# A change to a kernel

A Trainium2 kernel in Tile. Each change is traced through the code before it is run; then its result is given, and at the end why.

## The inputs

From the reference program:

~~~python
D_MODEL = 1024
BATCH = 1
SEQ = 1024
DEPTH = 2
DEC_BATCH = 1
DEC_SEQ = 64
PAST_LEN = 512
CHUNK = 64
Q_BLOCK = 128
N_EVEN = (DEPTH + 1) // 2
N_ODD = DEPTH // 2
EPS = 1e-6
SB_HEADS = 8
SB_DIM = 64
SB_WIDTH = SB_HEADS * SB_DIM
HG_HEADS = 4
HG_DK = 128
HG_DV = 128
HG_KW = HG_HEADS * HG_DK
HG_VW = HG_HEADS * HG_DV
EVEN_SPLITS = (SB_WIDTH, 2 * SB_WIDTH, 3 * SB_WIDTH, 3 * SB_WIDTH + HG_KW,
               3 * SB_WIDTH + 2 * HG_KW, 3 * SB_WIDTH + 2 * HG_KW + HG_VW)
EVEN_IN = 3 * SB_WIDTH + 2 * HG_KW + 2 * HG_VW
EVEN_OUT = SB_WIDTH + HG_VW
LRU_WIDTH = D_MODEL
LRU_BLOCKS = 8
LRU_BLK = LRU_WIDTH // LRU_BLOCKS
CONV_W = 4
C_SCALE = 8.0
D_FF = -(-8 * D_MODEL // (3 * 256)) * 256
N_MOD = 6
kernel_name = "hybrid_stickbreak_hgrn2_rglru_stream_step"
f32 = jnp.float32
~~~

The reference program's inputs, by name, type and shape:

~~~text
x_prompt: float32 [1, 1024, 1024]
x_sample: float32 [1, 64, 1024]
cache_sb_k: float32 [1, 1, 512, 8, 64]
cache_sb_v: float32 [1, 1, 512, 8, 64]
state_hgrn: float32 [1, 1, 4, 128, 128]
state_conv: float32 [1, 1, 3, 1024]
state_lru: float32 [1, 1, 1024]
c_prompt: float32 [1, 1024]
c_sample: float32 [1, 1024]
norm_mix: float32 [2, 1024]
norm_ffn: float32 [2, 1024]
w_ada: float32 [2, 1024, 6144]
b_ada: float32 [2, 6144]
w_in_even: float32 [1, 1024, 3584]
w_out_even: float32 [1, 1024, 1024]
hg_gnorm: float32 [1, 512]
hg_lb_logits: float32 [3, 512]
w_in_odd: float32 [1, 1024, 2048]
conv_w: float32 [1, 4, 1024]
conv_b: float32 [1, 1024]
lru_wa: float32 [1, 8, 128, 128]
lru_ba: float32 [1, 1024]
lru_wx: float32 [1, 8, 128, 128]
lru_bx: float32 [1, 1024]
lru_lambda: float32 [1, 1024]
w_out_odd: float32 [1, 1024, 1024]
ffn_wg: float32 [2, 1024, 2816]
ffn_wu: float32 [2, 1024, 2816]
ffn_wd: float32 [2, 2816, 1024]
final_norm: float32 [1024]
~~~

## The kernel

This version passes the check below. Parts that the changes do not touch are left out, as marked.

~~~python
from contextlib import ExitStack
import numpy as np
import concourse.bass as bass
import concourse.tile as tile
from concourse import mybir
from concourse._compat import with_exitstack
F32 = mybir.dt.float32
F32R = mybir.dt.float32r
U8 = mybir.dt.uint8
AF = mybir.ActivationFunctionType
ALU = mybir.AluOpType
P = 128
NP_ = 1024
NS = 64
NT = NP_ + NS
KD = 8
FF = 22
EPS = 1e-6
CH = [(0, 384), (384, 384), (768, 320)]
RNG = [[(0, 384, 0)], [(384, 384, 0)], [(768, 256, 0), (1024, 64, 1)]]
LEVELS = (1, 2, 4, 8, 16, 32)
SOON = 4000
LATE = 4000
# ... lines 24 to 26 left out
def hybrid_encoder(ctx: ExitStack, tc: tile.TileContext, I, O):
    nc = tc.nc
    V, S, G, PE = nc.vector, nc.scalar, nc.gpsimd, nc.tensor
    dma = nc.sync.dma_start
    const = ctx.enter_context(tc.tile_pool(name="const", bufs=1))
    unit = ctx.enter_context(tc.tile_pool(name="unit", bufs=8))
    wp = ctx.enter_context(tc.tile_pool(name="wp", bufs=2))
    psum = ctx.enter_context(tc.tile_pool(name="psum", bufs=2, space=bass.MemoryType.PSUM))
    dram = ctx.enter_context(tc.tile_pool(name="dram", bufs=1, space=bass.MemoryType.DRAM))
    def phase_pool(name):
        return tc.tile_pool(name=name, bufs=1, reuse_waits="tile")
    def soon():
        return tc.high_priority(offset=SOON)
    def later():
        return tc.high_priority(offset=-LATE)
    def bank(tag):
        return psum.tile([P, 512], F32, name="ps_" + tag, tag=tag, bufs={"mm": 2, "z": 2, "t": 2, "o": 2}[tag])
    def u(tag, dt=F32, name=None):
        return unit.tile([P, NT], dt, name=name or "u" + tag, tag="u" + tag)
    def split(src, hi, lo, lo_eng=None):
        S.copy(hi, src)
        (lo_eng or G).tensor_sub(lo, src, hi.bitcast(F32))
    def raw_tile():
        return wp.tile([P, 1024], F32, name="w_raw", tag="w_raw")
    def load_w(src, pool=None, tag="w"):
        pool = pool or wp
        raw = raw_tile()
        dma(raw, src)
        hi = pool.tile([P, 1024], F32R, name="w_hi", tag=tag + "_hi", bufs=2)
        lo = pool.tile([P, 1024], F32R, name="w_lo", tag=tag + "_lo", bufs=2)
        with soon():
            split(raw, hi, lo)
        return hi, lo
    def passes(w, h, k):
        hi, lo = w
        return ((hi, h[0][k]), (hi, h[1][k]), (lo, h[0][k]))
    tick = []
    def gemm_chunk(w, h, consume, ci, ks):
        c0, n = CH[ci]
        ps = bank("mm")
# ... lines 67 to 74 left out
        if tick:
            tick[0]()
    def gemm(w, h, consume, ks=range(KD)):
        for ci in range(3):
            gemm_chunk(w, h, consume, ci, ks)
    def gemm_group(blocks, h):
        for ci in range(3):
            for w, consume in blocks:
                gemm_chunk(w, h, consume, ci, range(KD))
    vec = const.tile([P, V_END], F32, name="vec")
    c_sb = const.tile([P, KD, 2], F32, name="c_sb")
    ident = const.tile([P, P], F32, name="ident")
    masks = const.tile([P, 6, P], U8, name="masks")
    causal = const.tile([P, P], F32, name="causal")
    strict = const.tile([P, P], F32, name="strict")
    ones = const.tile([P, P], F32, name="ones")
    eps = const.tile([P, 1], F32, name="eps")
    sc = const.tile([P, KD, 2], F32, name="sc")
    mods = [const.tile([P, 48, 2], F32, name=f"mods{l}") for l in range(2)]
    scale = [[const.tile([P, KD, 2], F32, name=f"scale{l}{i}") for i in range(2)] for l in range(2)]
# ... lines 95 to 100 left out
    def load_consts():
        dma(ident, I["ident"])
        dma(causal, I["causal"])
        dma(strict, I["strict"])
        mraw = raw_tile()
        dma(mraw[:, :768], I["masks"])
        V.tensor_copy(masks.rearrange("p a b -> p (a b)"), mraw[:, :768])
    def mod(l, i):
        return mods[l][:, i * KD:(i + 1) * KD, :]
    def finish_mods(l, i, j0=0, j1=KD):
        m = mods[l][:, i * KD + j0:i * KD + j1, :]
        b = vec[:, V_BADA + l * 48 + i * KD + j0:V_BADA + l * 48 + i * KD + j1]
        V.tensor_add(m, m, b.unsqueeze(2).to_broadcast([P, j1 - j0, 2]))
        if i in (2, 5):
            V.tensor_scalar_add(m, m, 1.0)
        if i in (1, 4):
            w = i // 3
            g = vec[:, V_NORM + (2 * l + w) * KD + j0:V_NORM + (2 * l + w) * KD + j1]
            V.scalar_tensor_tensor(scale[l][w][:, j0:j1, :], m, 1.0, g.unsqueeze(2).to_broadcast([P, j1 - j0, 2]),
                                   ALU.add, ALU.mult)
    def mods_pe(t):
        raw = raw_tile()
        dma(raw, I["ada0"][t])
        ps = bank("o")
        for k in range(KD):
            PE.matmul(ps[:, :2], raw[:, k * P:(k + 1) * P], sc[:, k, :], start=(k == 0), stop=(k == KD - 1))
        V.tensor_copy(mods[0][:, t, :], ps[:, :2])
    def load_cbc(pool, tag, v0, k0, nk):
        t = pool.tile([P, 2, nk], F32, name="cbc", tag=tag)
        dma(t, I["cT2"][:, k0:k0 + nk].partition_broadcast(P))
        for v in range(2):
            sg = raw_tile()
            S.activation(sg[:, :nk], t[:, v, :], AF.Sigmoid)
            V.tensor_mul(t[:, v, :], t[:, v, :], sg[:, :nk])
        return t
    def mods_dve(dst, row, cb, junk, k0, nk):
        raw = raw_tile()
        dma(raw[:, :nk], I["adaT"][row][:, k0:k0 + nk])
        for v in range(2):
            V.scalar_tensor_tensor(junk(), raw[:, :nk], 1.0, cb[:, v, :], ALU.mult, ALU.mult,
                                   accum_out=dst[:, v:v + 1])
    def slots(pool, tag, bufs, n, per, width=384):
        box = []
        def get():
            i = len(box) % (n * per)
            if len(box) < n * per and i % per == 0:
                get.tiles.append(pool.tile([P, per, width], F32, name="ntmp", tag=tag, bufs=bufs))
            box.append(0)
            return get.tiles[i // per][:, i % per, :]
        get.tiles = []
        return get
    def norm_stats(ci, x, tmp, keep=None):
        c0, n = CH[ci]
        accs = [tmp()[:, :n], tmp()[:, :n]]
        for k in range(KD):
            xs = x[k][:, c0:c0 + n]
            e = 1 if k in (1, 4, 7) else 0
            if k < 2:
                S.activation(accs[e], xs, AF.Square)
            else:
                sq = tmp()[:, :n]
                S.activation(sq, xs, AF.Square)
                (G if e else V).tensor_add(accs[e], accs[e], sq)
        ps = bank("o")
        for e in range(2):
            PE.matmul(ps[:, :n], ones, accs[e], start=(e == 0), stop=(e == 1))
        rs = (keep or tmp)()[:, :n]
        S.activation(rs, ps[:, :n], AF.Sqrt, bias=eps, scale=1.0 / 1024)
        V.reciprocal(rs, rs)
        return rs
    def norm_apply(ci, k, x, rs, l, w, h, tmp):
        c0, n = CH[ci]
        v = tmp()[:, :n]
        V.tensor_mul(v, x[k][:, c0:c0 + n], rs)
        for r0, rn, b in RNG[ci]:
            o = r0 - c0
            V.tensor_scalar(v[:, o:o + rn], v[:, o:o + rn], scale[l][w][:, k, b:b + 1],
                            mods[l][:, (3 * w) * KD + k, b:b + 1], ALU.mult, ALU.add)
        split(v, h[0][k][:, c0:c0 + n], h[1][k][:, c0:c0 + n])
    def new_h(hi_tag, lo_tag):
        return [u(hi_tag, F32R, "h_hi") for _ in range(KD)], [u(lo_tag, F32R, "h_lo") for _ in range(KD)]
    def norm_into(l, w, hi_tag, lo_tag, x, tmp):
        box = []
        def after(ci):
            if not box:
                box.append(new_h(hi_tag, lo_tag))
            rs = norm_stats(ci, x, tmp)
            for k in range(KD):
                norm_apply(ci, k, x, rs, l, w, box[0], tmp)
        return box, after
    def project(ws, hs, x, gate, after=None):
        nk = len(ws)
        for ci, (c0, n) in enumerate(CH):
            for m in range(KD):
                ps = bank("z" if m % 2 else "t")
                i = 0
                for (whi, wlo), (hhi, hlo) in zip(ws, hs):
                    for a, b in ((whi, hhi), (whi, hlo), (wlo, hhi)):
                        PE.matmul(ps[:, :n], a[:, m * P:(m + 1) * P], b[:, c0:c0 + n],
                                  start=(i == 0), stop=(i == 3 * nk - 1))
                        i += 1
                with soon():
                    for r0, rn, b in RNG[ci]:
                        V.scalar_tensor_tensor(x[m][:, r0:r0 + rn], ps[:, r0 - c0:r0 - c0 + rn], gate[:, m, b:b + 1],
                                               x[m][:, r0:r0 + rn], ALU.mult, ALU.add)
            if after is not None:
                after(ci)
    def ffn(l, x, h, fp, after):
        pend = []
        def down(fs, aft=None):
            ws = [load_w(I["wd"][l, f], fp, "wd") for f, _ in fs]
            project(ws, [hh for _, hh in fs], x, mod(l, 5), aft)
        def gate_up(f, wx=None):
            sg = {}
            hid = [None, None]
            def gate_c(ci, c0, n, ps):
                sg[ci] = fp.tile([P, 384], F32, name="sg", bufs=6 if f < 2 else 6)
                S.activation(sg[ci][:, :n], ps, AF.Silu)
            def up_c(ci, c0, n, ps):
                if hid[0] is None:
                    hid[:] = [fp.tile([P, NT], F32R, name="hid_hi", bufs=3), fp.tile([P, NT], F32R, name="hid_lo", bufs=3)]
                t = sg[ci][:, :n]
                V.tensor_mul(t, t, ps)
                split(t, hid[0][:, c0:c0 + n], hid[1][:, c0:c0 + n], V)
            pool, tag = (fp, "wd") if wx else (None, "w")
            wg = load_w(I["wg"][l, f], pool, tag)
            wu = load_w(I["wu"][l, f], pool, tag)
            return [(wg, gate_c), (wu, up_c)], (f, hid)
        b0, p0 = gate_up(0)
        b1, p1 = gate_up(1, True)
        gemm_group(b0 + b1, h)
        pend += [p0, p1]
        for f in range(2, FF):
            blocks, p = gate_up(f)
            for w, consume in blocks:
                gemm(w, h, consume)
            pend.append(p)
            if len(pend) == 3:
                down(pend[:2])
                pend = pend[2:]
        down(pend, after)
    o_dram = dram.tile([KD, P, NT], F32, name="o_dram")
    wi = I["w_in_even"]
    with phase_pool("mix") as mp:
        def sm(shape, name, dt=F32):
            return mp.tile(shape, dt, name=name, tag="sm", bufs=3)
        ntmp = lambda: sm([P, 384], "ntmp")
        btmp = slots(mp, "W", 4, 3, 5)
        x = [u("A", name="x") for _ in range(KD)]
        for c0, n in CH:
            for k in range(KD):
                dma(x[k][:, c0:c0 + n], I["xT"][:, k, c0:c0 + n])
        rs = [norm_stats(ci, x, btmp, ntmp) for ci in range(3)]
        h = new_h("B", "C")
        first = [wi[4], wi[8]]
        ws = []
        banks = {}
        for k in range(KD):
            mods_pe(k)
            mods_pe(KD + k)
            finish_mods(0, 0, k, k + 1)
            finish_mods(0, 1, k, k + 1)
            for ci in range(3):
                norm_apply(ci, k, x, rs[ci], 0, 0, h, btmp)
            if k == 0:
                ws = [load_w(s_) for s_ in first]
                for bi in range(2):
                    for ci in range(3):
                        banks[bi, ci] = bank(("mm", "mm", "t", "z", "z", "t")[3 * bi + ci])
            for bi in range(2):
                for ci, (c0, n) in enumerate(CH):
                    for i, (a, b) in enumerate(passes(ws[bi], h, k)):
                        PE.matmul(banks[bi, ci][:, :n], a[:, k * P:(k + 1) * P], b[:, c0:c0 + n],
                                  start=(k == 0 and i == 0), stop=(k == KD - 1 and i == 2))
        load_consts()
        def copy_to(dst):
            def c(ci, c0, n, ps):
                S.copy(dst[:, c0:c0 + n], ps)
            return c
        def attn_in(pr):
            kf, vf, qf = (u("A", name=nm) for nm in ("kf", "vf", "qf"))
            if pr == 0:
                for bi, t in enumerate((kf, vf)):
                    for ci, (c0, n) in enumerate(CH):
                        copy_to(t)(ci, c0, n, banks[bi, ci][:, :n])
            else:
                gemm(load_w(wi[4 + pr]), h, copy_to(kf))
                gemm(load_w(wi[8 + pr]), h, copy_to(vf))
            gemm(load_w(wi[pr]), h, copy_to(qf))
            dma(O["kT"][:, pr, :], kf)
            dma(O["vT"][:, pr, :], vf)
            return kf, vf, qf
        def attn_prep(pr, hh, kf, vf, qf):
            r = 64 * hh
            ck = sm([P, 512], "ck")
            dma(ck[r:r + 64], I["ckT"][r:r + 64, pr, :])
            cv = sm([P, 4, 64], "cv")
            dma(cv, I["cv"][:, :, pr * P + r:pr * P + r + 64])
            ks = mp.tile([P, 1600], F32R, name="ks", tag="kv", bufs=3)
            for d0, src in ((0, kf[:, :1024]), (1024, ck), (1536, kf[:, 1024:])):
                d1 = d0 + src.shape[1]
                S.copy(ks[r:r + 64, d0:d1], src[r:r + 64])
                G.tensor_sub(ks[64 - r:128 - r, d0:d1], src[r:r + 64], ks[r:r + 64, d0:d1].bitcast(F32))
            vs = mp.tile([P, 13, 2, 64], F32R, name="vs", tag="kv", bufs=3)
            S.copy(vs[:, 8:12, 0, :], cv)
            G.tensor_sub(vs[:, 8:12, 1, :], cv, vs[:, 8:12, 0, :].bitcast(F32))
            for tg in range(3):
                ps = bank("t").rearrange("p (a b) -> p a b", a=4)
                nt = 4 if tg < 2 else 1
                rows = P if tg < 2 else 64
                for a in range(nt):
                    c0 = (tg * 4 + a) * P
                    PE.transpose(ps[:rows, a, :], vf[:, c0:c0 + rows], ident)
                d0 = tg * 4 if tg < 2 else 12
                src = ps[:rows, 0:nt, r:r + 64]
                S.copy(vs[:rows, d0:d0 + nt, 0, :], src)
                V.tensor_sub(vs[:rows, d0:d0 + nt, 1, :], src, vs[:rows, d0:d0 + nt, 0, :].bitcast(F32))
            return ks, vs
        def attn_w(r, g, qf, ks):
            q0 = 256 * g
            nq = 256 if g < 4 else 64
            M = P if g < 4 else 64
            qs = mp.tile([P, 2, 256], F32R, name="qs", tag="qs", bufs=3)
            for rr in (r, 64 - r):
                S.copy(qs[rr:rr + 64, 0, :nq], qf[r:r + 64, q0:q0 + nq])
            for rr in (r, 64 - r):
                G.tensor_sub(qs[rr:rr + 64, 1, :nq], qf[r:r + 64, q0:q0 + nq], qs[r:r + 64, 0, :nq].bitcast(F32))
            subs = []
            for s in range(2 if g < 4 else 1):
                nk = (2 * g + s + 1) * P if g < 4 else 576
                k0 = 0 if g < 4 else 1024
                W = mp.tile([P, 2, 1024], F32, name="W", tag="W", bufs=4)
                for b0 in range(0, nk, 512):
                    bn = min(512, nk - b0)
                    z = bank("z")
                    for j in range(2):
                        PE.matmul(z[:M, :bn], qs[:, j, s * P:s * P + M], ks[:, k0 + b0:k0 + b0 + bn],
                                  start=(j == 0), stop=(j == 1))
                    S.activation(W[:M, 0, b0:b0 + bn], z[:M, :bn], AF.Sigmoid, scale=-0.125)
                    S.activation(W[:M, 1, b0:b0 + bn], z[:M, :bn], AF.Sigmoid, scale=0.125)
                om, be = W[:M, 0, :], W[:M, 1, :]
                d = nk - M
                V.tensor_tensor_scan(om[:, d:nk][:, ::-1], om[:, d:nk][:, ::-1], causal[:M, :M][:, ::-1],
                                     1.0, ALU.mult, ALU.max)
                G.tensor_mul(be[:, d:nk], be[:, d:nk], strict[:M, :M])
                if d:
                    V.tensor_tensor_scan(om[:, 0:d][:, ::-1], om[:, 0:d][:, ::-1], om[:, 0:d][:, ::-1],
                                         om[:, d:d + 1], ALU.mult, ALU.bypass)
                V.tensor_mul(be[:, 0:nk - 1], be[:, 0:nk - 1], om[:, 1:nk])
                subs.append(be)
            return subs
        def attn_o(pr, r, g, subs, vs):
            q0 = 256 * g
            nq = 256 if g < 4 else 64
            po = bank("o")
            if g < 4:
                tiles = [(kt, 256 if kt <= 2 * g else 128) for kt in range(2 * g + 2)]
                for t0 in range(0, len(tiles), 2):
                    pt = bank("t")
                    off = 0
                    for kt, _ in tiles[t0:t0 + 2]:
                        for s in range(2):
                            if kt <= 2 * g + s:
                                PE.transpose(pt[:, off:off + P], subs[s][:, kt * P:(kt + 1) * P], ident)
                                off += P
                    wt = mp.tile([P, 2, 512], F32R, name="wt", tag="wt", bufs=2)
                    S.copy(wt[:, 0, :off], pt[:, :off])
                    V.tensor_sub(wt[:, 1, :off], pt[:, :off], wt[:, 0, :off].bitcast(F32))
                    off = 0
                    for kt, w_ in tiles[t0:t0 + 2]:
                        for j in range(2):
                            PE.matmul(po[:, 256 - w_:256], vs[:, kt].rearrange("p a b -> p (a b)"),
                                      wt[:, j, off:off + w_], start=(kt == 0 and j == 0),
                                      stop=(kt == 2 * g + 1 and j == 1), skip_group_check=True)
                        off += w_
            else:
                pt = bank("t")
                for kt in range(5):
                    kn = P if kt < 4 else 64
                    PE.transpose(pt[:kn, kt * 64:kt * 64 + 64], subs[0][:, kt * P:kt * P + kn], ident[:64, :64])
                wt = mp.tile([P, 2, 512], F32R, name="wt", tag="wt", bufs=2)
                for rows, a, b in ((P, 0, 256), (64, 256, 320)):
                    S.copy(wt[:rows, 0, a:b], pt[:rows, a:b])
                    V.tensor_sub(wt[:rows, 1, a:b], pt[:rows, a:b], wt[:rows, 0, a:b].bitcast(F32))
                for kt in range(5):
                    kn = P if kt < 4 else 64
                    for j in range(2):
                        PE.matmul(po[:, :64], vs[:kn, 8 + kt].rearrange("p a b -> p (a b)"),
                                  wt[:kn, j, kt * 64:kt * 64 + 64], start=(kt == 0 and j == 0),
                                  stop=(kt == 4 and j == 1))
            ot = sm([64, 2, 256], "ot")
            with soon():
                S.copy(ot[:, 0, :nq], po[64:128, :nq])
                V.tensor_add(ot[:, 1, :nq], po[0:64, :nq], ot[:, 0, :nq])
            dma(o_dram[pr, r:r + 64, q0:q0 + nq], ot[:, 1, :nq])
        lb = const.tile([P, 4], F32, name="lb")
        olb = const.tile([P, 4], F32, name="olb")
        def hgrn_consts():
            lg = vec[:, V_LB:V_LB + 12].rearrange("p (r h) -> p r h", r=3)
            mx = sm([P, 4], "mx")
            e3 = sm([P, 3, 4], "e3")
            V.tensor_max(mx, lg[:, 0, :], lg[:, 1, :])
            V.tensor_max(mx, mx, lg[:, 2, :])
            V.tensor_sub(e3, lg, mx.unsqueeze(1).to_broadcast([P, 3, 4]))
            S.activation(e3, e3, AF.Exp)
            V.tensor_add(mx, e3[:, 0, :], e3[:, 1, :])
            V.tensor_add(mx, mx, e3[:, 2, :])
            V.reciprocal(mx, mx)
            V.tensor_mul(lb, e3[:, 0, :], mx)
            V.tensor_scalar(olb, lb, -1.0, 1.0, ALU.mult, ALU.add)
        def hgrn_in(hd):
            def un(name):
                if hd % 2 == 0 or name == "hvT":
                    return u("A", name=name)
                return mp.tile([P, NT], F32, name=name, tag="W", bufs=4)
            Q, K, F, gt, vf = (un(nm) for nm in ("hQ", "hK", "hF", "hg", "hvT"))
            def q_c(ci, c0, n, ps):
                t = ntmp()[:, :n]
                S.activation(t, ps, AF.Sigmoid)
                V.scalar_tensor_tensor(Q[:, c0:c0 + n], ps, 128.0 ** -0.5, t, ALU.mult, ALU.mult)
            def f_c(ci, c0, n, ps):
                S.activation(F[:, c0:c0 + n], ps, AF.Sigmoid)
                V.tensor_scalar(F[:, c0:c0 + n], F[:, c0:c0 + n], olb[:, hd:hd + 1], lb[:, hd:hd + 1],
                                ALU.mult, ALU.add)
                V.tensor_scalar(K[:, c0:c0 + n], F[:, c0:c0 + n], -1.0, 1.0, ALU.mult, ALU.add)
            def g_c(ci, c0, n, ps):
                S.activation(gt[:, c0:c0 + n], ps, AF.Sigmoid)
                V.tensor_mul(gt[:, c0:c0 + n], gt[:, c0:c0 + n], ps)
            gemm(load_w(wi[16 + hd]), h, f_c)
            gemm(load_w(wi[12 + hd]), h, q_c)
            gemm(load_w(wi[20 + hd]), h, copy_to(vf))
            gemm(load_w(wi[24 + hd]), h, g_c)
            return Q, K, F, gt, vf
        def hgrn(hd, Q, K, F, gt, vf):
            vt = mp.tile([P, 9, P], F32, name="vt", tag="kv", bufs=3)
            A = mp.tile([P, 9, P], F32, name="A", tag="kv", bufs=3)
            def tok_major(dst, src):
                for tg in range(3):
                    ps = bank("t").rearrange("p (a b) -> p a b", a=4)
                    nt = 4 if tg < 2 else 1
                    rows = P if tg < 2 else 64
                    for a in range(nt):
                        c0 = (tg * 4 + a) * P
                        PE.transpose(ps[:rows, a, :], src[:, c0:c0 + rows], ident)
                    S.copy(dst[:rows, tg * 4:tg * 4 + nt, :], ps[:rows, :nt, :])
            tok_major(vt, vf)
            def level(mask):
                out = []
                for tg in range(3):
                    ps = bank("z" if tg % 2 == 0 else "t").rearrange("p (a b) -> p a b", a=4)
                    nt = 4 if tg < 2 else 1
                    L = P if tg < 2 else 64
                    for a in range(nt):
                        c0 = (tg * 4 + a) * P
                        PE.matmul(ps[:L, a, :L], K[:, c0:c0 + L], Q[:, c0:c0 + L], start=True, stop=True)
                    out.append((A[:L, tg * 4:tg * 4 + nt, :L], ps[:L, :nt, :L], L, nt))
                return mask, out
            def merge(mask, out):
                for dst, src, L, nt in out:
                    if mask is None:
                        V.tensor_mul(dst, src, ident[:L, :L].unsqueeze(1).to_broadcast([L, nt, L]))
                    else:
                        V.copy_predicated(dst, masks[:L, mask, :L].unsqueeze(1).to_broadcast([L, nt, L]), src)
# ... lines 464 to 488 left out
            kt = mp.tile([P, 9, P], F32, name="kt", tag="wt", bufs=2)
            tok_major(kt, K)
            St = mp.tile([P, 10, P], F32, name="St", tag="wt", bufs=2)
# ... lines 492 to 506 left out
            for tg in range(3):
                po = bank("z")
                nt = 4 if tg < 2 else 1
                L = P if tg < 2 else 64
                for a in range(nt):
                    n = tg * 4 + a
                    c0 = n * P
                    po_n = po[:, a * P:a * P + L]
                    PE.matmul(po_n, vt[:L, n, :], A[:L, n, :L], start=True, stop=(n == 0))
                    if n > 0:
                        PE.matmul(po_n, St[:, n - 1, :] if n < 8 else hs0, Q[:, c0:c0 + L],
                                  start=False, stop=True)
                w_ = nt * L
                c0 = tg * 512
                sq = sm([P, 512], "hsq")[:, :w_]
                S.activation(sq, po[:, :w_], AF.Square)
                pn = bank("o")
                PE.matmul(pn[:, :w_], ones, sq, start=True, stop=True)
                S.activation(sq, pn[:, :w_], AF.Sqrt, bias=eps, scale=1.0 / 128)
                V.reciprocal(sq, sq)
                V.tensor_mul(sq, sq, po[:, :w_])
                V.scalar_tensor_tensor(sq, sq, vec[:, V_GN + hd:V_GN + hd + 1], gt[:, c0:c0 + w_], ALU.mult, ALU.mult)
                dma(o_dram[4 + hd, :, c0:c0 + w_], sq)
        part = const.tile([P, 24, 2], F32, name="part")
        def ada_part(k):
            cb = load_cbc(mp, "cb", 0, 256 * k, 256)
            dst = part if k else mods[0][:, 16:40, :]
            for r_ in range(24):
                mods_dve(dst[:, r_, :], r_, cb, lambda: sm([P, 256], "junk", mybir.dt.bfloat16), 256 * k, 256)
            if k:
                V.tensor_add(mods[0][:, 16:40, :], mods[0][:, 16:40, :], part)
        ins = {0: attn_in(0)}
        pend = None
        prep = attn_prep(0, 0, *ins[0])
        for hd in range(8):
            pr, hh = divmod(hd, 2)
            ks, vs = prep
            for g in range(5):
                subs = attn_w(64 * hh, g, ins[pr][2], ks)
                if pend:
                    attn_o(*pend)
                pend = (pr, 64 * hh, g, subs, vs)
                if g == 0 and hh == 0:
                    with later():
                        if pr < 3:
                            ins[pr + 1] = attn_in(pr + 1)
                        else:
                            hgrn_consts()
                            h_in = hgrn_in(0)
                if g == 2 and hd < 7:
                    prep = attn_prep((hd + 1) // 2, 1 - hh, *ins[(hd + 1) // 2])
        attn_o(*pend)
        for hd in range(4):
            nxt = None
            if hd < 3:
                with later():
                    nxt = hgrn_in(hd + 1)
            with later():
                ada_part(hd)
            hgrn(hd, *h_in)
            h_in = nxt
        for i in (2, 3, 4):
            finish_mods(0, i)
        x = [u("B", name="x") for _ in range(KD)]
        for k in range(KD):
            dma(x[k], I["xT"][:, k, :])
        box, after = norm_into(0, 1, "A", "C", x, slots(mp, "kv", 3, 3, 4))
        for g in range(4):
            hs, ws = [], []
            for j in range(2):
                kt = 2 * g + j
                if g < 3:
                    hi, lo = (u("C" if g < 2 else "A", F32R, nm) for nm in ("o_hi", "o_lo"))
                else:
                    hi, lo = (mp.tile([P, NT], F32R, name=nm, tag="W", bufs=4) for nm in ("o_hi", "o_lo"))
                for c0, n in ((0, 512), (512, 512), (1024, 64)):
                    raw = sm([P, 512], "o_raw")[:, :n]
                    dma(raw, o_dram[kt, :, c0:c0 + n])
                    split(raw, hi[:, c0:c0 + n], lo[:, c0:c0 + n], V)
                hs.append((hi, lo))
                ws.append(load_w(I["w_out_even"][kt]))
            project(ws, hs, x, mod(0, 2), after if g == 3 else None)
    with phase_pool("ffn0") as fp:
        ntmp = lambda: fp.tile([P, 384], F32, name="ntmp", bufs=10)
        cb = load_cbc(fp, "cb", 0, 0, 1024)
        todo = [(0, 5, j) for j in range(KD)] + [(1, i, j) for i in range(6) for j in range(KD)]
        def ada_some(n):
            for _ in range(min(n, len(todo))):
                l, i, j = todo.pop(0)
                t = i * KD + j
                mods_dve(mods[l][:, t, :], l * 48 + t - 16, cb,
                         lambda: fp.tile([P, 1024], mybir.dt.bfloat16, name="junk", bufs=1), 0, 1024)
                if j == KD - 1:
                    finish_mods(l, i)
        ada_some(8)
        box2, after = norm_into(1, 0, "A", "C", x, ntmp)
        cnt = [0]
        def ada_tick():
            cnt[0] += 1
            if cnt[0] > 12 and cnt[0] % 2 == 0:
                with later():
                    ada_some(1)
        tick.append(ada_tick)
        ffn(0, x, box[0], fp, after)
        tick.clear()
    h = box2[0]
    with phase_pool("odd") as gp:
        un = lambda name, dt=F32, w=NT: gp.tile([P, w], dt, name=name, tag="un", bufs=8)
        lam = vec[:, V_LAM:V_LAM + 8]
        ls, ls2, t1, t2, t3 = (gp.tile([P, 8], F32, name=nm) for nm in ("ls", "ls2", "t1", "t2", "t3"))
# ... lines 617 to 632 left out
        convp = gp.tile([P, KD, 3], F32, name="convp")
        convs = gp.tile([P, KD, 3], F32, name="convs")
        lrup = gp.tile([P, KD], F32, name="lrup")
        lrus = gp.tile([P, KD], F32, name="lrus")
        wio = I["w_in_odd"]
        OS = 1027
        def odd_in(j, wx=False):
            t = {}
            def g_c(ci, c0, n, ps):
                if "ge" not in t:
                    t["ge"] = un("ge")
                S.activation(t["ge"][:, c0:c0 + n], ps, AF.Gelu_apprx_tanh)
            def x_c(ci, c0, n, ps):
                if "xp" not in t:
                    t["xp"] = un("xp", F32, 1096)
                m = min(n, NP_ - c0)
                S.copy(t["xp"][:, 3 + c0:3 + c0 + m], ps[:, :m])
                if m < n:
                    S.copy(t["xp"][:, OS + 3:OS + 67], ps[:, m:n])
            pool, tag = (gp, "wx") if wx else (None, "w")
            return [(load_w(wio[8 + j], pool, tag), x_c), (load_w(wio[j], pool, tag), g_c)], t
        def odd_mid(j, t):
# ... lines 655 to 669 left out
            gw = gp.tile([P, 2, P], F32, name="gw", bufs=1)
            dma(gw[:, 0, :], I["lru_wa"][:, j, :])
            dma(gw[:, 1, :], I["lru_wx"][:, j, :])
            gwh = gp.tile([P, 2, P], F32R, name="gwh", bufs=2)
            gwl = gp.tile([P, 2, P], F32R, name="gwl", bufs=2)
# ... lines 675 to 679 left out
                def r_c(ci, c0, n, ps):
                    S.activation(tg[:, c0:c0 + n], ps, AF.Sigmoid, bias=bias)
# ... lines 682 to 699 left out
            hi = gp.tile([P, NT], F32R, name="o_hi", bufs=2)
            lo = gp.tile([P, NT], F32R, name="o_lo", bufs=2)
            split(ge, hi, lo)
            return hi, lo
        box, after = norm_into(1, 1, "A", "C", x, slots(gp, "un", 8, 6, 2))
        i0, t0 = odd_in(0)
        i1, t1_ = odd_in(1, True)
        gemm_group(i0 + i1, h)
        ts_ = [t0, t1_]
        hl = []
        for j in range(KD):
            hl.append(odd_mid(j, ts_[j]))
            if j + 2 < KD:
                blocks, t = odd_in(j + 2)
                for w, consume in blocks:
                    gemm(w, h, consume)
                ts_.append(t)
            if j % 2:
                ws = [load_w(I["w_out_odd"][j - 1 + i], gp, "wx") for i in range(2)]
                project(ws, hl, x, mod(1, 2), after if j == 7 else None)
                hl = []
        dma(O["convp"], convp)
        dma(O["convs"], convs)
        dma(O["lrup"], lrup)
        dma(O["lrus"], lrus)
    with phase_pool("ffn1") as fp:
        ntmp = lambda: fp.tile([P, 384], F32, name="ntmp", bufs=10)
        def final(ci):
            c0, n = CH[ci]
            rs = norm_stats(ci, x, ntmp)
            for k in range(KD):
                y = ntmp()[:, :n]
                V.scalar_tensor_tensor(y, x[k][:, c0:c0 + n], vec[:, V_NORM + 32 + k:V_NORM + 33 + k], rs,
                                       ALU.mult, ALU.mult)
                dma(O["yT"][:, k, c0:c0 + n], y)
        ffn(1, x, box[0], fp, final)
def _layout(i):
    t = np.ascontiguousarray
    g = {k: np.asarray(v) for k, v in i.items()}
    f = np.float32
    feat = lambda a: t(np.moveaxis(a.reshape(a.shape[:-1] + (-1, P)), -1, 0))
    d = {}
    x = np.concatenate([g["x_prompt"][0], g["x_sample"][0]], axis=0)
    d["xT"] = t(x.T.reshape(KD, P, NT).transpose(1, 0, 2))
    c = np.concatenate([g["c_prompt"], g["c_sample"]], axis=0)
    d["cT"] = t(c.T.reshape(KD, P, 2).transpose(1, 0, 2))
    d["cT2"] = t(c)
    blk = lambda w: t(w.reshape(KD, P, -1, P).transpose(2, 1, 0, 3).reshape(-1, P, KD * P))
    d["ada0"] = blk(g["w_ada"][0][:, :2048])
    aT = np.concatenate([g["w_ada"][0][:, 2048:], g["w_ada"][1]], axis=1)
    d["adaT"] = t(aT.T.reshape(80, P, 1024))
    d["w_in_even"] = blk(g["w_in_even"][0])
    d["w_out_even"] = t(g["w_out_even"][0].reshape(KD, P, 1024))
    d["w_in_odd"] = blk(g["w_in_odd"][0])
    d["w_out_odd"] = t(g["w_out_odd"][0].reshape(KD, P, 1024))
    d["wg"] = np.stack([blk(g["ffn_wg"][l]) for l in range(2)])
    d["wu"] = np.stack([blk(g["ffn_wu"][l]) for l in range(2)])
    d["wd"] = t(g["ffn_wd"].reshape(2, FF, P, 1024))
    d["lru_wa"] = t(g["lru_wa"][0].transpose(1, 0, 2))
    d["lru_wx"] = t(g["lru_wx"][0].transpose(1, 0, 2))
    d["ckT"] = t(g["cache_sb_k"][0, 0].reshape(512, 4, P).transpose(2, 1, 0))
    d["cv"] = t(g["cache_sb_v"][0, 0].reshape(4, P, 512).transpose(1, 0, 2))
    d["s0"] = t(g["state_hgrn"][0, 0].transpose(1, 0, 2))
    vs = [np.concatenate([feat(g["norm_mix"][0]), feat(g["norm_ffn"][0]), feat(g["norm_mix"][1]),
                          feat(g["norm_ffn"][1]), feat(g["final_norm"])], axis=1),
          feat(g["hg_lb_logits"]).reshape(P, 12), feat(g["hg_gnorm"][0]),
          t(feat(g["conv_w"][0]).transpose(0, 2, 1)).reshape(P, 32), feat(g["conv_b"][0]),
          feat(g["lru_ba"][0]), feat(g["lru_bx"][0]), feat(g["lru_lambda"][0]),
          feat(g["b_ada"]).reshape(P, 96), feat(g["state_lru"][0, 0]),
          t(feat(g["state_conv"][0, 0]).transpose(0, 2, 1)).reshape(P, 24)]
    d["vecs"] = np.concatenate(vs, axis=1)
    d["ident"] = np.eye(P, dtype=f)
    s_, q_ = np.arange(P)[:, None], np.arange(P)[None, :]
    d["causal"] = (q_ >= s_).astype(f)
    d["strict"] = (q_ < s_).astype(f)
    d["masks"] = t(np.stack([((s_ // (2 * m) == q_ // (2 * m)) & ((s_ // m) % 2 == 0) & ((q_ // m) % 2 == 1))
                             for m in LEVELS], axis=1).reshape(P, 768).astype(f))
    return d
_OUT = {"yT": (P, KD, NT), "kT": (P, 4, NT), "vT": (P, 4, NT), "Sp": (P, 4, P), "Ss": (P, 4, P),
        "convp": (P, KD, 3), "convs": (P, KD, 3), "lrup": (P, KD), "lrus": (P, KD)}
def kernel(**inputs):
    import concourse.bacc as _bacc
    from concourse.bass_utils import run_bass_kernel_spmd as _run
    d = _layout(inputs)
    nc = _bacc.Bacc("TRN2", target_bir_lowering=False, num_devices=1)
    ins = {k: nc.dram_tensor(f"in_{k}", a.shape, mybir.dt.from_np(a.dtype), kind="ExternalInput").ap()
           for k, a in d.items()}
    outs = {k: nc.dram_tensor(f"out_{k}", s, F32, kind="ExternalOutput").ap() for k, s in _OUT.items()}
    with tile.TileContext(nc) as tc:
        hybrid_encoder(tc, ins, outs)
    r = _run(nc, [{f"in_{k}": a for k, a in d.items()}], core_ids=[0]).results[0]
    o = {k: np.asarray(r[f"out_{k}"]) for k in _OUT}
    t = np.ascontiguousarray
    y = o["yT"].transpose(2, 1, 0).reshape(NT, 1024)
    k = o["kT"].transpose(2, 1, 0).reshape(NT, 8, 64)
    v = o["vT"].transpose(2, 1, 0).reshape(NT, 8, 64)
    conv = lambda a: t(a.transpose(2, 1, 0).reshape(1, 1, 3, 1024))
    lru = lambda a: t(a.T.reshape(1, 1, 1024))
    st = lambda a: t(a.transpose(1, 0, 2)[None, None])
    return (t(y[None, :NP_]), t(y[None, NP_:]), t(k[None, None, :NP_]), t(v[None, None, :NP_]), st(o["Sp"]),
            conv(o["convp"]), lru(o["lrup"]), t(k[None, None, NP_:]), t(v[None, None, NP_:]), st(o["Ss"]),
            conv(o["convs"]), lru(o["lrus"]))
~~~

## The check

Each version is built for the chip and then run in the instruction-level simulator with its race detector on. The run must end, and the outputs must be finite and agree with the reference within bounds. A version can fail by a data race, a semaphore race, a deadlock, NaN or inf, wrong values, a read of memory that it has not written, or a refusal by the build. The simulator fills memory that was never written with NaN and refuses most reads of bytes that still belong to an earlier tile. Tile gives a tile its slot at its first write; tiles of one tag take their slots in the order in which the code first writes them, while other ready work may be reordered; a deadlock over slots is found when the kernel is built.

## Change 1, to the kernel above

~~~diff
--- before.py
+++ after.py
@@ -6,6 +6,7 @@
 from concourse._compat import with_exitstack
 F32 = mybir.dt.float32
 F32R = mybir.dt.float32r
+BF16 = mybir.dt.bfloat16
 U8 = mybir.dt.uint8
 AF = mybir.ActivationFunctionType
 ALU = mybir.AluOpType
@@ -118,27 +119,23 @@
             g = vec[:, V_NORM + (2 * l + w) * KD + j0:V_NORM + (2 * l + w) * KD + j1]
             V.scalar_tensor_tensor(scale[l][w][:, j0:j1, :], m, 1.0, g.unsqueeze(2).to_broadcast([P, j1 - j0, 2]),
                                    ALU.add, ALU.mult)
-    def mods_pe(t):
-        raw = raw_tile()
+    def mods_pe(t, raw):
         dma(raw, I["ada0"][t])
         ps = bank("o")
         for k in range(KD):
             PE.matmul(ps[:, :2], raw[:, k * P:(k + 1) * P], sc[:, k, :], start=(k == 0), stop=(k == KD - 1))
-        V.tensor_copy(mods[0][:, t, :], ps[:, :2])
-    def load_cbc(pool, tag, v0, k0, nk):
-        t = pool.tile([P, 2, nk], F32, name="cbc", tag=tag)
-        dma(t, I["cT2"][:, k0:k0 + nk].partition_broadcast(P))
+        V.tensor_copy(mods[0][:, KD + t, :], ps[:, :2])
+    def load_cbc(t, sg):
+        dma(t, I["cT2"].partition_broadcast(P))
         for v in range(2):
-            sg = raw_tile()
-            S.activation(sg[:, :nk], t[:, v, :], AF.Sigmoid)
-            V.tensor_mul(t[:, v, :], t[:, v, :], sg[:, :nk])
+            S.activation(sg, t[:, v, :], AF.Sigmoid)
+            V.tensor_mul(t[:, v, :], t[:, v, :], sg)
         return t
-    def mods_dve(dst, row, cb, junk, k0, nk):
-        raw = raw_tile()
-        dma(raw[:, :nk], I["adaT"][row][:, k0:k0 + nk])
+    def mods_dve(l, t, cb, raw, junk):
+        dma(raw, I["adaT"][l * 48 + t])
         for v in range(2):
-            V.scalar_tensor_tensor(junk(), raw[:, :nk], 1.0, cb[:, v, :], ALU.mult, ALU.mult,
-                                   accum_out=dst[:, v:v + 1])
+            V.scalar_tensor_tensor(junk(), raw, 1.0, cb[:, v, :], ALU.mult, ALU.mult,
+                                   accum_out=mods[l][:, t, v:v + 1])
     def slots(pool, tag, bufs, n, per, width=384):
         box = []
         def get():
@@ -168,14 +165,17 @@
         S.activation(rs, ps[:, :n], AF.Sqrt, bias=eps, scale=1.0 / 1024)
         V.reciprocal(rs, rs)
         return rs
-    def norm_apply(ci, k, x, rs, l, w, h, tmp):
+    def norm_apply(ci, k, x, rs, l, w, h, tmp, act=False):
         c0, n = CH[ci]
         v = tmp()[:, :n]
         V.tensor_mul(v, x[k][:, c0:c0 + n], rs)
         for r0, rn, b in RNG[ci]:
             o = r0 - c0
-            V.tensor_scalar(v[:, o:o + rn], v[:, o:o + rn], scale[l][w][:, k, b:b + 1],
-                            mods[l][:, (3 * w) * KD + k, b:b + 1], ALU.mult, ALU.add)
+            A, B = scale[l][w][:, k, b:b + 1], mods[l][:, (3 * w) * KD + k, b:b + 1]
+            if act:
+                S.activation(v[:, o:o + rn], v[:, o:o + rn], AF.Identity, bias=B, scale=A)
+            else:
+                V.tensor_scalar(v[:, o:o + rn], v[:, o:o + rn], A, B, ALU.mult, ALU.add)
         split(v, h[0][k][:, c0:c0 + n], h[1][k][:, c0:c0 + n])
     def new_h(hi_tag, lo_tag):
         return [u(hi_tag, F32R, "h_hi") for _ in range(KD)], [u(lo_tag, F32R, "h_lo") for _ in range(KD)]
@@ -214,7 +214,7 @@
             sg = {}
             hid = [None, None]
             def gate_c(ci, c0, n, ps):
-                sg[ci] = fp.tile([P, 384], F32, name="sg", bufs=6 if f < 2 else 6)
+                sg[ci] = fp.tile([P, 384], F32, name="sg", bufs=4)
                 S.activation(sg[ci][:, :n], ps, AF.Silu)
             def up_c(ci, c0, n, ps):
                 if hid[0] is None:
@@ -244,7 +244,7 @@
     with phase_pool("mix") as mp:
         def sm(shape, name, dt=F32):
             return mp.tile(shape, dt, name=name, tag="sm", bufs=3)
-        ntmp = lambda: sm([P, 384], "ntmp")
+        ntmp = lambda: mp.tile([P, 384], F32, name="rs", tag="qs", bufs=3)
         btmp = slots(mp, "W", 4, 3, 5)
         x = [u("A", name="x") for _ in range(KD)]
         for c0, n in CH:
@@ -252,16 +252,17 @@
                 dma(x[k][:, c0:c0 + n], I["xT"][:, k, c0:c0 + n])
         rs = [norm_stats(ci, x, btmp, ntmp) for ci in range(3)]
         h = new_h("B", "C")
-        first = [wi[4], wi[8]]
+        first = [wi[16], wi[12]]
         ws = []
         banks = {}
+        cb = load_cbc(mp.tile([P, 2, 1024], F32, name="cbc", tag="W", bufs=4), raw_tile())
         for k in range(KD):
-            mods_pe(k)
-            mods_pe(KD + k)
+            mods_pe(k, mp.tile([P, 1024], F32, name="raw_pe", tag="wt", bufs=2))
+            mods_dve(0, k, cb, mp.tile([P, 1024], F32, name="raw_dve", tag="kv", bufs=3), lambda: sm([P, 1024], "junk", BF16))
             finish_mods(0, 0, k, k + 1)
             finish_mods(0, 1, k, k + 1)
             for ci in range(3):
-                norm_apply(ci, k, x, rs[ci], 0, 0, h, btmp)
+                norm_apply(ci, k, x, rs[ci], 0, 0, h, btmp, True)
             if k == 0:
                 ws = [load_w(s_) for s_ in first]
                 for bi in range(2):
@@ -279,13 +280,8 @@
             return c
         def attn_in(pr):
             kf, vf, qf = (u("A", name=nm) for nm in ("kf", "vf", "qf"))
-            if pr == 0:
-                for bi, t in enumerate((kf, vf)):
-                    for ci, (c0, n) in enumerate(CH):
-                        copy_to(t)(ci, c0, n, banks[bi, ci][:, :n])
-            else:
-                gemm(load_w(wi[4 + pr]), h, copy_to(kf))
-                gemm(load_w(wi[8 + pr]), h, copy_to(vf))
+            gemm(load_w(wi[4 + pr]), h, copy_to(kf))
+            gemm(load_w(wi[8 + pr]), h, copy_to(vf))
             gemm(load_w(wi[pr]), h, copy_to(qf))
             dma(O["kT"][:, pr, :], kf)
             dma(O["vT"][:, pr, :], vf)
@@ -409,11 +405,7 @@
             V.tensor_mul(lb, e3[:, 0, :], mx)
             V.tensor_scalar(olb, lb, -1.0, 1.0, ALU.mult, ALU.add)
         def hgrn_in(hd):
-            def un(name):
-                if hd % 2 == 0 or name == "hvT":
-                    return u("A", name=name)
-                return mp.tile([P, NT], F32, name=name, tag="W", bufs=4)
-            Q, K, F, gt, vf = (un(nm) for nm in ("hQ", "hK", "hF", "hg", "hvT"))
+            Q, K, F, gt, vf = (u("A", name=nm) for nm in ("hQ", "hK", "hF", "hg", "hvT"))
             def q_c(ci, c0, n, ps):
                 t = ntmp()[:, :n]
                 S.activation(t, ps, AF.Sigmoid)
@@ -426,14 +418,19 @@
             def g_c(ci, c0, n, ps):
                 S.activation(gt[:, c0:c0 + n], ps, AF.Sigmoid)
                 V.tensor_mul(gt[:, c0:c0 + n], gt[:, c0:c0 + n], ps)
-            gemm(load_w(wi[16 + hd]), h, f_c)
-            gemm(load_w(wi[12 + hd]), h, q_c)
+            if hd == 0:
+                for bi, fn in enumerate((f_c, q_c)):
+                    for ci, (c0, n) in enumerate(CH):
+                        fn(ci, c0, n, banks[bi, ci][:, :n])
+            else:
+                gemm(load_w(wi[16 + hd]), h, f_c)
+                gemm(load_w(wi[12 + hd]), h, q_c)
             gemm(load_w(wi[20 + hd]), h, copy_to(vf))
             gemm(load_w(wi[24 + hd]), h, g_c)
             return Q, K, F, gt, vf
         def hgrn(hd, Q, K, F, gt, vf):
-            vt = mp.tile([P, 9, P], F32, name="vt", tag="kv", bufs=3)
-            A = mp.tile([P, 9, P], F32, name="A", tag="kv", bufs=3)
+            vt = mp.tile([P, 9, P], F32, name="vt", tag="W", bufs=4)
+            A = mp.tile([P, 9, P], F32, name="A", tag="W", bufs=4)
             def tok_major(dst, src):
                 for tg in range(3):
                     ps = bank("t").rearrange("p (a b) -> p a b", a=4)
@@ -527,54 +524,44 @@
                 V.tensor_mul(sq, sq, po[:, :w_])
                 V.scalar_tensor_tensor(sq, sq, vec[:, V_GN + hd:V_GN + hd + 1], gt[:, c0:c0 + w_], ALU.mult, ALU.mult)
                 dma(o_dram[4 + hd, :, c0:c0 + w_], sq)
-        part = const.tile([P, 24, 2], F32, name="part")
-        def ada_part(k):
-            cb = load_cbc(mp, "cb", 0, 256 * k, 256)
-            dst = part if k else mods[0][:, 16:40, :]
-            for r_ in range(24):
-                mods_dve(dst[:, r_, :], r_, cb, lambda: sm([P, 256], "junk", mybir.dt.bfloat16), 256 * k, 256)
-            if k:
-                V.tensor_add(mods[0][:, 16:40, :], mods[0][:, 16:40, :], part)
-        ins = {0: attn_in(0)}
+        def ada_part(n):
+            cb = load_cbc(mp.tile([P, 2, 1024], F32, name="cbc", tag="W", bufs=4),
+                          mp.tile([P, 1024], F32, name="cbs", tag="W", bufs=4))
+            for t in range(16 + 8 * n, 24 + 8 * n):
+                mods_dve(0, t, cb, mp.tile([P, 1024], F32, name="ada_raw", tag="W", bufs=4),
+                         lambda: sm([P, 1024], "junk", BF16))
+            finish_mods(0, 2 + n)
+        hgrn_consts()
+        h_in = hgrn_in(0)
         pend = None
-        prep = attn_prep(0, 0, *ins[0])
-        for hd in range(8):
-            pr, hh = divmod(hd, 2)
-            ks, vs = prep
-            for g in range(5):
-                subs = attn_w(64 * hh, g, ins[pr][2], ks)
-                if pend:
-                    attn_o(*pend)
-                pend = (pr, 64 * hh, g, subs, vs)
-                if g == 0 and hh == 0:
-                    with later():
-                        if pr < 3:
-                            ins[pr + 1] = attn_in(pr + 1)
-                        else:
-                            hgrn_consts()
-                            h_in = hgrn_in(0)
-                if g == 2 and hd < 7:
-                    prep = attn_prep((hd + 1) // 2, 1 - hh, *ins[(hd + 1) // 2])
+        for st in range(4):
+            with later():
+                a_in = attn_in(st)
+            if st < 3:
+                with later():
+                    ada_part(st)
+            hgrn(st, *h_in)
+            prep = attn_prep(st, 0, *a_in)
+            for hh in range(2):
+                ks, vs = prep
+                for g in range(5):
+                    subs = attn_w(64 * hh, g, a_in[2], ks)
+                    if pend:
+                        attn_o(*pend)
+                    pend = (st, 64 * hh, g, subs, vs)
+                    if g == 0 and hh == 0 and st < 3:
+                        with later():
+                            h_in = hgrn_in(st + 1)
+                    if g == 2 and hh == 0:
+                        prep = attn_prep(st, 1, *a_in)
         attn_o(*pend)
-        for hd in range(4):
-            nxt = None
-            if hd < 3:
-                with later():
-                    nxt = hgrn_in(hd + 1)
-            with later():
-                ada_part(hd)
-            hgrn(hd, *h_in)
-            h_in = nxt
-        for i in (2, 3, 4):
-            finish_mods(0, i)
         x = [u("B", name="x") for _ in range(KD)]
         for k in range(KD):
             dma(x[k], I["xT"][:, k, :])
         box, after = norm_into(0, 1, "A", "C", x, slots(mp, "kv", 3, 3, 4))
         for g in range(4):
             hs, ws = [], []
-            for j in range(2):
-                kt = 2 * g + j
+            for kt in (4 + g, g):
                 if g < 3:
                     hi, lo = (u("C" if g < 2 else "A", F32R, nm) for nm in ("o_hi", "o_lo"))
                 else:
@@ -582,28 +569,26 @@
                 for c0, n in ((0, 512), (512, 512), (1024, 64)):
                     raw = sm([P, 512], "o_raw")[:, :n]
                     dma(raw, o_dram[kt, :, c0:c0 + n])
-                    split(raw, hi[:, c0:c0 + n], lo[:, c0:c0 + n], V)
+                    split(raw, hi[:, c0:c0 + n], lo[:, c0:c0 + n])
                 hs.append((hi, lo))
                 ws.append(load_w(I["w_out_even"][kt]))
             project(ws, hs, x, mod(0, 2), after if g == 3 else None)
     with phase_pool("ffn0") as fp:
-        ntmp = lambda: fp.tile([P, 384], F32, name="ntmp", bufs=10)
-        cb = load_cbc(fp, "cb", 0, 0, 1024)
+        ntmp = lambda: fp.tile([P, 384], F32, name="ntmp", bufs=8)
+        cb = load_cbc(fp.tile([P, 2, 1024], F32, name="cbc"), fp.tile([P, 1024], F32, name="junk"))
         todo = [(0, 5, j) for j in range(KD)] + [(1, i, j) for i in range(6) for j in range(KD)]
         def ada_some(n):
             for _ in range(min(n, len(todo))):
                 l, i, j = todo.pop(0)
-                t = i * KD + j
-                mods_dve(mods[l][:, t, :], l * 48 + t - 16, cb,
-                         lambda: fp.tile([P, 1024], mybir.dt.bfloat16, name="junk", bufs=1), 0, 1024)
+                mods_dve(l, i * KD + j, cb, fp.tile([P, 1024], F32, name="ada_raw"),
+                         lambda: fp.tile([P, 1024], BF16, name="junk"))
                 if j == KD - 1:
                     finish_mods(l, i)
-        ada_some(8)
         box2, after = norm_into(1, 0, "A", "C", x, ntmp)
         cnt = [0]
         def ada_tick():
             cnt[0] += 1
-            if cnt[0] > 12 and cnt[0] % 2 == 0:
+            if cnt[0] <= 8 or cnt[0] % 2 == 0:
                 with later():
                     ada_some(1)
         tick.append(ada_tick)
@@ -723,7 +708,7 @@
         dma(O["lrup"], lrup)
         dma(O["lrus"], lrus)
     with phase_pool("ffn1") as fp:
-        ntmp = lambda: fp.tile([P, 384], F32, name="ntmp", bufs=10)
+        ntmp = lambda: fp.tile([P, 384], F32, name="ntmp", bufs=8)
         def final(ci):
             c0, n = CH[ci]
             rs = norm_stats(ci, x, ntmp)
@@ -745,9 +730,9 @@
     d["cT"] = t(c.T.reshape(KD, P, 2).transpose(1, 0, 2))
     d["cT2"] = t(c)
     blk = lambda w: t(w.reshape(KD, P, -1, P).transpose(2, 1, 0, 3).reshape(-1, P, KD * P))
-    d["ada0"] = blk(g["w_ada"][0][:, :2048])
-    aT = np.concatenate([g["w_ada"][0][:, 2048:], g["w_ada"][1]], axis=1)
-    d["adaT"] = t(aT.T.reshape(80, P, 1024))
+    d["ada0"] = blk(g["w_ada"][0][:, 1024:2048])
+    aT = np.concatenate([g["w_ada"][0], g["w_ada"][1]], axis=1)
+    d["adaT"] = t(aT.T.reshape(96, P, 1024))
     d["w_in_even"] = blk(g["w_in_even"][0])
     d["w_out_even"] = t(g["w_out_even"][0].reshape(KD, P, 1024))
     d["w_in_odd"] = blk(g["w_in_odd"][0])
@@ -785,7 +770,7 @@
     ins = {k: nc.dram_tensor(f"in_{k}", a.shape, mybir.dt.from_np(a.dtype), kind="ExternalInput").ap()
            for k, a in d.items()}
     outs = {k: nc.dram_tensor(f"out_{k}", s, F32, kind="ExternalOutput").ap() for k, s in _OUT.items()}
-    with tile.TileContext(nc) as tc:
+    with tile.TileContext(nc, schedule_with_timeline_sim=True) as tc:
         hybrid_encoder(tc, ins, outs)
     r = _run(nc, [{f"in_{k}": a for k, a in d.items()}], core_ids=[0]).results[0]
     o = {k: np.asarray(r[f"out_{k}"]) for k in _OUT}
~~~

### Trace

1. Hunks in order.
 - `BF16` is named.
 - `mods_pe` takes `raw` and writes `mods[0][:, KD + t]`.
 - `load_cbc` and `mods_dve` take their buffers as arguments, and `adaT` is indexed `l * 48 + t`.
 - `norm_apply` gains an ACT form.
 - `sg` goes from 6 to 4 buffers.
 - In "mix", `ntmp` moves from tag `sm` to `qs`, a `cbc` tile enters tag `W`, and raws enter `wt` and `kv`.
 - The preloaded banks now serve `wi[16]` and `wi[12]`, read by `hgrn_in(0)`.
 - `hgrn_in` uses only tag `uA`; `vt` and `A` move to `W`.
 - `ada_part` uses `W`, and the main loop interleaves hgrn and attention.
 - The output projection order is `(4 + g, g)`, with `lo` on GpSimd.
 - ffn0 and ffn1 have `ntmp` 8; ffn0 has a new `ada_raw`, a shared `junk` tag and a new tick rule.
 - Host layouts change, and `schedule_with_timeline_sim=True` is added.

2. Indices of the modulation. `ada0` holds columns 1024:2048, so 8 blocks; `mods_pe(k)` for k=0..7 writes columns 8..15. `mods_dve(0, k, ...)` reads rows 0..7 and writes columns 0..7. `finish_mods(0, 0, k, k+1)` and `(0, 1, k, k+1)` follow both. `adaT` has 48+48=96 blocks of 128 rows. `ada_part(n)` covers t=16+8n..23+8n, so n=0,1,2 gives 16..39, and `finish_mods(0, 2 + n)` matches each. ffn0's `todo` covers 40..47 and all 48 of layer 1. Each column is written once.

3. Are ffn0's columns ready before their readers? The tick fires on `cnt[0] <= 8 or cnt[0] % 2 == 0`. `gemm_group` for f=0,1 gives 12 ticks; tick 8 handles (0,5,7) and calls `finish_mods(0,5)`. The first `down` comes after f=2, at 18 ticks. The other 48 entries take ticks 10,12,...,104 out of 22·2·3=132. `norm_into(1, 0)` runs in the final `down`, after all of them. The writes precede the reads in code order, so `later()` cannot turn them round.

4. Is the ACT form legal? `AF.Identity, bias=B, scale=A` takes two `[P,1]` SBUF operands; the Trainium skill's ScalarE page gives `func(scale * in + bias)` with per-partition pointer operands, and identity is filler in every table set. The value is the same affine as before, in place on `v`.

5. Preloaded banks. `("mm","mm","t","z","z","t")` takes both slots of mm, t and z; `mods_pe` uses `o` only. After the k loop come `load_consts()` and `hgrn_consts()`, neither with a PSUM tile, then `hgrn_in(0)`. It drains bi=0 with `f_c` (`first[0]=wi[16]`) and bi=1 with `q_c` (`wi[12]`) before its own gemms ask for `mm`. Both closures get `banks[bi, ci][:, :n]`, the shape that gemm passes. Nothing requests z or t between.

6. Tag `W`, prologue. `slots(mp, "W", 4, 3, 5)` makes three tiles of 7680 B; 8 temporaries per chunk, 24 in all, exceed 15, so all three exist before `cbc`. `cbc` (8192 B) takes the fourth slot. The slot size was already 8192 B through `W` `[P,2,1024]`. The next `W` tile is in `ada_part(0)`, after all readers of these four.

7. Tag `W`, st=1. `pend` is g=4 of st=0 and holds one tile. `ada_part(1)` writes `cbc`, `cbs`, then `ada_raw`: 1+3=4, and `cbs` frees after the multiply, so raws can rotate. Then `vt` and `A` follow with `cbc` freed: 3 live. `attn_w` g=0 needs two after hgrn: 3 live, then `attn_o(*pend)`. At g=1 there are two pending and two new, 4. At st=0 `pend` is None; at st=3 there is no `ada_part`. Does `vt` wait on low-priority work? Yes, but that work waits on nothing later, so this costs time only.

8. Tag `uA`, 8 slots. `hgrn_in(0)` 5 and `attn_in(0)` 3 make 8. `hgrn_in(1)`, issued at g=0, needs 5, all freed by `hgrn(0, ...)`, which is earlier. `attn_in(1)` needs 3, freed by st=0's last `attn_w` and prep; `attn_o` reads only `subs` and `vs`. The same count holds at st=3.

9. Tag `kv`, 3 slots. At `attn_prep(st, 0)` the pending `vs` plus new `ks`, `vs` is 3. At g==2 of hh=0, `ks0`, `vs0`, `ks1` fill it and `vs1` needs a fourth. Does this close a cycle? `vs1` needs `ks0` released, whose last readers are the z matmuls of g=3 and g=4. Those need `qs` and z banks. The g=3 sigmoids need two `W` slots, free since `attn_o` of g=1; the g=2 subs hold the other two. The g=4 matmuls need two z banks (512 and 64 columns), not a `W` slot, so `ks0` is released. Then `vs1` is written, its t banks drain and `attn_o` of g=2 runs. No cycle.

10. Tag `qs`, 3 slots. The three `rs` live through the k loop; the next users are `q_c` temporaries. At g=0, `hgrn_in(st+1)` puts three temporaries before g=1's `qs`; they need mm banks, weights and the `uA` slots of step 8. None depends on g=1, so the order is only slow.

11. Tags `sm` and `wt`. Junk is 1024·2=2048 B, the size of `[P,512]` F32. `raw_pe` is 4096 B under `St` at 5120 B. `raw_dve` is 4096 B under `vs` at 6656 B. Nothing grows, and the old `cb` and `part` are gone.

12. ffn0 space: `ntmp` −3072, `sg` −3072, `junk` +2048, `ada_raw` +4096, sum 0. `sg` at 4: a plain gemm holds 3, and the group holds 2 per chunk, each consumed by its `up_c`. `ntmp` at 8: two accumulators plus squares, then one `rs` with rotating `v`.

13. Projection. `w_out_even[kt]` and `o_dram[kt]` use the same kt; g=0..3 gives {4,0},{5,1},{6,2},{7,3}, all eight. `split` on GpSimd reads SBUF only. The `o_dram` writes of both halves precede in code.

14. hgrn is partly left out. Its printed `A` reads sit within the merged `[:L, :L]` regions; the unseen lines are not guessed at. Formerly an odd head held all four `W` slots with Q, K, F and gt, now held by none of these.

15. Weighing: the riskiest new access is the shared `W` rotation across `ada_part`, `vt`/`A` and the pending subs; it peaks at 4, and `attn_o(*pend)` after the first `attn_w` releases the oldest. Second is the `kv` look-ahead of step 9, closed by g=4's matmuls needing no `W`. The scheduler option stays an unknown. The forecast is a pass.

Verdict before the run: it passes the check (chance of passing: 80 in 100).

### Result

The version passed the check.

## Why change 1 passed

A near version deadlocked:

~~~text
DeadlockException: Deadlock detected!
Tile raw_dve_398 (needed by I-399, InstDMACopy from kernel.py::135) is waiting for a slot of tag 'kv' of pool 'mix' (bufs=3); all of that tag's slots are held by raw_dve_224, raw_dve_294, raw_dve_346.
Tile cbc_1116 (needed by I-1118, InstDMACopy from kernel.py::129) is waiting for a slot of tag 'W' of pool 'mix' (bufs=4); all of that tag's slots are held by cbc_205, ntmp_126, ntmp_135, ntmp_150.
Tile junk_226 (needed by I-227, InstTensorScalarPtr from kernel.py::137) is waiting for a slot of tag 'sm' of pool 'mix' (bufs=3); all of that tag's slots are held by ntmp_145, ntmp_166, ntmp_186.
[cut]
~~~

From that version to this one:

~~~diff
--- before.py
+++ after.py
@@ -245,5 +245,5 @@
         def sm(shape, name, dt=F32):
             return mp.tile(shape, dt, name=name, tag="sm", bufs=3)
-        ntmp = lambda: sm([P, 384], "ntmp")
+        ntmp = lambda: mp.tile([P, 384], F32, name="rs", tag="qs", bufs=3)
         btmp = slots(mp, "W", 4, 3, 5)
         x = [u("A", name="x") for _ in range(KD)]
~~~

The easiest place to break is the prologue's tag `sm`, which has 3 buffers. `rs = [norm_stats(ci, x, btmp, ntmp) for ci in range(3)]` makes three tiles that stay live until `norm_apply` at k=7. In the same loop `mods_dve` now asks for `sm([P, 1024], "junk", BF16)`. The line that keeps this right is `ntmp = lambda: mp.tile([P, 384], F32, name="rs", tag="qs", bufs=3)`: the three `rs` fill `qs`, which nothing else asks for until `q_c`, and `sm` is free for junk.

The near version has `ntmp = lambda: sm([P, 384], "ntmp")`. Its message shows `junk_226` waiting for `sm`, all held by `ntmp_145`, `ntmp_166`, `ntmp_186`, likely the three `rs`. The instruction that writes junk also gives the modulation through `accum_out`; `finish_mods` and then `norm_apply` need it, and only `norm_apply` frees `rs`. That closes the cycle. The waits on `kv` (three `raw_dve` held) and `W` (`cbc_205` and three `ntmp`) follow from it. The rule, from the message and the code, is that a slot comes free only after its tile's last access, for `rs` its last reader.

Before the change `ntmp` was on `sm` too, but `mods_pe` used no `sm` tile there.

On a chip. No chip run of this version is shown, and a pass in the simulator leaves that open.

The trace in hindsight. Step 10 came nearest: it states that "The three `rs` live through the k loop" and that the next `qs` users are the `q_c` temporaries, which is what keeps the prologue free. Step 11 checked junk in `sm` by size only (2048 B) and never asked who holds the three `sm` slots during the loop, so the move of `rs` off `sm` was not named as the protection, and step 15 ranked the `W` and `kv` rotations instead. The pass settles the doubts of steps 7, 9 and 10 and the scheduler option, as far as this build and simulator go. Step 5's "the shape that gemm passes" and step 14 rest on left-out lines.

To carry over. When a change adds a scratch tile to a loop, count which tiles of that tag stay live across the loop, and check whether their last reader needs the result of the instruction that writes the scratch; a size check alone does not show this.
